# A change to a kernel

A Trainium2 kernel in raw Bass. Each change is traced through the code before it is run; then its result is given, and at the end why.

## The inputs

From the reference program:

~~~python
D_MODEL = 2048
BATCH = 1
SEQ = 512
DEPTH = 1
DEC_BATCH = 1
DEC_SEQ = 32
PAST_LEN = 512
CHUNK = 64
Q_BLOCK = 128
SB_HEAD_DIM = 128
SB_WIDTH = D_MODEL // 2
SB_HEADS = SB_WIDTH // SB_HEAD_DIM
RW_HEAD_DIM = 64
RW_WIDTH = D_MODEL // 2
RW_HEADS = RW_WIDTH // RW_HEAD_DIM
RW_DECAY_RANK = 64
RW_A_RANK = 64
RW_GATE_RANK = 128
RW_PROJ = 3 * RW_WIDTH + RW_DECAY_RANK + RW_A_RANK + RW_GATE_RANK
RW_SPLITS = [RW_WIDTH, 2 * RW_WIDTH, 3 * RW_WIDTH, 3 * RW_WIDTH + RW_DECAY_RANK,
             3 * RW_WIDTH + RW_DECAY_RANK + RW_A_RANK]
N_BRANCH = 2
IN_PROJ = 3 * SB_WIDTH + RW_PROJ + N_BRANCH * D_MODEL
IN_SPLITS = [SB_WIDTH, 2 * SB_WIDTH, 3 * SB_WIDTH, 3 * SB_WIDTH + RW_PROJ,
             3 * SB_WIDTH + RW_PROJ + D_MODEL]
PEER_HEADS = 8
PEER_NKEYS = 128
PEER_EXPERTS = PEER_NKEYS * PEER_NKEYS
PEER_QDIM = 256
PEER_HALF = PEER_QDIM // 2
PEER_TOPK = 16
PEER_TOKEN_BLOCK = 128
RMS_EPS = 1e-6
GN_EPS = 64e-5
~~~

The reference program's inputs, by name, type and shape:

~~~text
x_prompt: float32 [1, 512, 2048]
x_sample: float32 [1, 32, 2048]
cache_sb_k: float32 [1, 1, 512, 8, 128]
cache_sb_v: float32 [1, 1, 512, 8, 128]
state_rwkv_wkv: float32 [1, 1, 16, 64, 64]
state_rwkv_shift: float32 [1, 1, 1, 3328]
norm1_g: float32 [1, 2048]
w_in: float32 [1, 2048, 10496]
rw_mu: float32 [1, 3328]
rw_w0: float32 [1, 1024]
rw_w2: float32 [1, 64, 1024]
rw_a0: float32 [1, 1024]
rw_a2: float32 [1, 64, 1024]
rw_g2: float32 [1, 128, 1024]
rw_k_k: float32 [1, 1024]
rw_k_a: float32 [1, 1024]
rw_r_k: float32 [1, 16, 64]
rw_ln_g: float32 [1, 1024]
rw_ln_b: float32 [1, 1024]
w_branch_sb: float32 [1, 1024, 2048]
w_branch_rw: float32 [1, 1024, 2048]
w_out: float32 [1, 2048, 2048]
norm2_g: float32 [1, 2048]
peer_wq: float32 [1, 2048, 2048]
peer_k1: float32 [1, 128, 128]
peer_k2: float32 [1, 128, 128]
peer_u: float32 [1, 16384, 2048]
peer_v: float32 [1, 16384, 2048]
final_norm_g: float32 [2048]
~~~

## The kernel

This version passes the check below. Parts that the changes do not touch are left out, as marked.

~~~python
from contextlib import ExitStack
import numpy as np
import concourse.bass as bass
from concourse import mybir
F32 = mybir.dt.float32
F32R = mybir.dt.float32r
U32 = mybir.dt.uint32
I32 = mybir.dt.int32
ACT = mybir.ActivationFunctionType
ALU = mybir.AluOpType
AX_X = mybir.AxisListType.X
P = 128
D = 2048
KB = D // P
SEQ, DEC, PAST = 512, 32, 512
T = SEQ + DEC
H2 = T // 2
HEADS = 8
RW = 1024
PAIRS = RW // P
CH = 64
CHUNKS = SEQ // CH
# ... lines 23 to 28 left out
PH, NK, TOPK = 8, 128, 16
NEXP = NK * NK
TD = 416
# ... lines 32 to 38 left out
ZCOL = {3: 0, 1: 128, 2: 512, 0: 928}
# ... lines 40 to 43 left out
GBUF = 3
# ... lines 45 to 69 left out
class Sems:
    def __init__(self, nc, ctx):
        self.nc, self.ctx, self.known = nc, ctx, {}
    def __getitem__(self, name):
        if name not in self.known:
            self.known[name] = self.ctx.enter_context(self.nc.semaphore(name))
# ... lines 76 to 88 left out
class Stream:
    def __init__(self, S, raw, hi, lo, base=0):
        self.S, self.raw, self.hi, self.lo, self.base = S, raw, hi, lo, base
        self.loaded = [S["w_loaded0"], S["w_loaded1"]]
        self.hi_done, self.split_done, self.used = S["w_hi"], S["w_split"], S["w_used"]
    def phase(self, base):
        return Stream(self.S, self.raw, self.hi, self.lo, base)
# ... lines 96 to 99 left out
    def load(self, sp, src, c, per=0, i=0):
        sp.wait_ge(self.split_done, 2 * per * i + 2 * (self.base + c) + 2)
# ... lines 102 to 105 left out
    def split_hi(self, act, c, per=0, i=0):
        act.wait_ge(self.loaded[c % 2], per * 8 * i + 16 * ((self.base + c) // 2 + 1))
        act.wait_ge(self.used, 2 * per * i + 2 * (self.base + c) + 2)
        act.activation(self.hi[:, c % 2, :], self.raw[:, c % 2, :], ACT.Copy).then_inc(self.hi_done, 2)
    def split_lo(self, pool, c, per=0, i=0):
        pool.wait_ge(self.hi_done, 2 * per * i + 2 * (self.base + c) + 2)
        pool.tensor_tensor(self.lo[:, c % 2, :], self.raw[:, c % 2, :], self.hi[:, c % 2, :].bitcast(F32),
                           ALU.subtract).then_inc(self.split_done, 2)
    def half(self, t, c, h):
        return t[:, c % 2, :].rearrange("p (k e n) -> p k e n", k=2, e=2)[:, :, h, :]
    def split_hi_half(self, act, c, h):
        if h == 0:
            act.wait_ge(self.loaded[c % 2], 16 * ((self.base + c) // 2 + 1))
        act.wait_ge(self.used, 2 * (self.base + c) + h + 1)
        act.activation(self.half(self.hi, c, h), self.half(self.raw, c, h), ACT.Copy).then_inc(self.hi_done, 1)
    def split_lo_half(self, pool, c, h):
        pool.wait_ge(self.hi_done, 2 * (self.base + c) + h + 1)
        pool.tensor_tensor(self.half(self.lo, c, h), self.half(self.raw, c, h), self.half(self.hi, c, h).bitcast(F32),
                           ALU.subtract).then_inc(self.split_done, 1)
    def ready(self, pe, c, per=0, i=0, half=1):
        pe.wait_ge(self.split_done, 2 * per * i + 2 * (self.base + c) + 5 + half)
    def wait_used(self, eng, c, per=0, i=0, half=1):
        eng.wait_ge(self.used, 2 * per * i + 2 * (self.base + c) + 5 + half)
class Rows:
    def __init__(self, S, A, u_d, ui, uo, before, halves, per, iters, ui_slots, uo_slots):
        self.A, self.u_d, self.ui, self.uo, self.halves, self.per = A, u_d, ui, uo, halves, per
# ... lines 132 to 139 left out
        self.after = (self.first + steps // halves, self.turned0 + self.ni + steps,
                      [self.loaded0[b] + 16 * (steps // self.ni) if b < self.ni else self.loaded0[b] for b in range(4)], self.stored_at)
# ... lines 142 to 145 left out
    def load(self, sp, c, i=0):
# ... lines 147 to 156 left out
    def store(self, sp, c, i=0):
        sp.wait_ge(self.turned, self.per * i + (self.turned0 + c + 1 + self.ni))
        block = row(self.u_d, (self.per // self.halves) * i + (self.first + c // self.halves))
# ... lines 160 to 167 left out
def product(pe, pieces, w_hi, w_lo, x_hi, x_lo, blocks, first=True, last=True):
    blocks = list(range(blocks) if isinstance(blocks, int) else blocks)
    for k in blocks:
        for w, x in ((w_hi, x_hi), (w_hi, x_lo), (w_lo, x_hi)):
            for n, out in enumerate(pieces):
                a = first and k == blocks[0] and w is w_hi and x is x_hi
                z = last and k == blocks[-1] and w is w_lo
                mm = pe.matmul(out, w(k), x(k, n), start=a, stop=z)
        yield mm
def v_rows(A):
    return A["v"].rearrange("(g k p) (h n) -> g h p k n", k=2, p=P, h=2)
def build(nc, A, O):
    ctx = ExitStack()
    with ctx:
        S = Sems(nc, ctx)
        dram = lambda n, s: nc.dram_tensor(n, s, F32, kind="Internal").ap()
        gates_d = dram("gates_d", (2 * KB, P, T))
        o_d = dram("o_d", (KB, P, T))
        h_d = dram("h_d", (KB, P, T))
        g_d = dram("g_d", (GB_N, P, NK, GB_T))
        pre_d = dram("pre_d", (PRE, P, TD))
        u_d = dram("u_d", (NK, P, D))
        accs = ctx.enter_context(nc.psum_tensor("accs", [P, 4, 512], F32))
        acc = [accs[:, 2 * b:2 * b + 2, :] for b in range(2)]
        psS = ctx.enter_context(nc.psum_tensor("psS", [P, 2, 512], F32))
        psR = ctx.enter_context(nc.psum_tensor("psR", [P, 2, 512], F32))
        sball = lambda n, s, d=F32: ctx.enter_context(nc.sbuf_tensor(n, s, d))
# ... lines 195 to 201 stand in the diff
        base["experts"] = at
        with ExitStack() as front:
            sbf = lambda n, s, d=F32: front.enter_context(nc.sbuf_tensor(n, s, d))
            xh = sbf("xh", [P, KB, T], F32R)
            xl = sbf("xl", [P, KB, T], F32R)
            with ExitStack() as ctx1:
                X = ctx1.enter_context(nc.sbuf_tensor("X", [P, KB, T], F32))
                norm(nc, S, "n1", A, par, eps, psS, X, C_N1, src=lambda a, b: A["xT"][:, a:b, :], hi=xh, lo=xl, W=W,
                     ahead=[A["w_in"][0], A["w_in"][8]])
            rows = attention(nc, S, A, O, W.phase(0), [A["w_in"][48], A["w_in"][49]], acc, psS, psR, xh, xl, gates_d, o_d, u_d)
            rows = rwkv(nc, S, A, O, W.phase(base["rwkv"]), [A["w_br"][0], A["w_br"][1]], acc, psS, psR, xh, xl, par, eps, gates_d, o_d, u_d, rows)
        with ExitStack() as back:
            sbk = lambda n, s, d=F32: back.enter_context(nc.sbuf_tensor(n, s, d))
            hh, hl = sbk("hh", [P, KB, T], F32R), sbk("hl", [P, KB, T], F32R)
            load_h = lambda a, b: h_d[a:b].rearrange("k p t -> p k t")
            rows = mix(nc, S, A, W.phase(base["mix"]), [A["w_out"][0], A["w_out"][1]], acc, psS, psR, hh, hl, gates_d, o_d, u_d, rows)
            with ExitStack() as ctx2:
                X = ctx2.enter_context(nc.sbuf_tensor("X2", [P, KB, T], F32))
                out_projection(nc, S, A, W.phase(base["out"]), [A["w_q"][0], A["w_q"][1]], acc, psS, hh, hl, X, u_d, rows)
                norm(nc, S, "n2", A, par, eps, psS, X, C_N2, hi=hh, lo=hl, keep=load_h)
            IDX, GT = sbk("IDX", [P, P], U32), sbk("GT", [P, P])
# ... lines 223 to 229 stand in the diff
def norm(nc, S, tag, A, par, eps, ps, X, gain, src=None, hi=None, lo=None, out=None, W=None, ahead=(), keep=None):
    with ExitStack() as ctx:
        sb = lambda n, s, d=F32: ctx.enter_context(nc.sbuf_tensor(tag + n, s, d))
        SQ, RS, XT, ones = sb("SQ", [P, 2, T]), sb("RS", [P, T]), sb("XT", [P, 4, T]), sb("ones", [P, P])
        sem = lambda n: S[tag + n]
        block = ctx.enter_context(nc.Block())
        @block.sync
        def _(sp):
            if src is not None:
                for q in range(4):
# ... lines 240 to 242 left out
            for c, unit in enumerate(ahead):
                W.load(sp, unit, c)
            if keep is not None:
# ... lines 246 to 248 left out
            if out is not None:
# ... lines 250 to 255 left out
        def _(act):
            for k in range(0 if keep is not None else KB):
                if src is not None and k % 4 == 0:
                    act.wait_ge(sem(f"loaded{k // 4}"), 16)
                if k >= 2:
                    act.wait_ge(sem("summed"), k - 1)
                act.activation(SQ[:, k % 2, :], X[:, k, :], ACT.Square).then_inc(sem("square"), 1)
            if keep is None:
                act.wait_ge(sem("summed"), KB)
            act.wait_ge(sem("set"), 3 if tag == "n1" else 1)
            act.activation(RS[:, :].rearrange("p (h t) -> p h t", h=2), ps[:, :, 0:H2], ACT.Sqrt,
                           bias=eps[:, 0:1], scale=1.0 / D).then_inc(sem("square"), 1)
            for c in range(len(ahead)):
                W.split_hi(act, c)
            if hi is not None:
                for k in range(KB):
                    act.wait_ge(sem("scaled"), k + 2)
                    act.activation(hi[:, k, :], XT[:, k % 4, :], ACT.Copy).then_inc(sem("hi"), 1)
        def split_lo(eng, k):
            eng.wait_ge(sem("hi"), k + 1)
            eng.tensor_tensor(lo[:, k, :], XT[:, k % 4, :], hi[:, k, :].bitcast(F32), ALU.subtract).then_inc(sem(f"lo{k % 2}"), 1)
# ... lines 277 to 287 left out
        def _(pe):
# ... lines 289 to 291 left out
            for k in range(0 if keep is not None else KB):
# ... lines 293 to 296 left out
                mm.then_inc(sem("summed"), 1)
        @block.vector
        def _(dve):
# ... lines 300 to 305 left out
            dve.wait_ge(sem("square"), 1 if keep is not None else KB + 1)
            dve.reciprocal(RS[:, :], RS[:, :]).then_inc(sem("scaled"), 1)
            dve.wait_ge(sem("scaled"), 1)
            for k in range(KB + 2):
                if k < KB:
                    if k >= 4 and hi is not None:
                        dve.wait_ge(sem(f"lo{k % 2}"), (k - 4) // 2 + 1)
# ... lines 313 to 319 left out
def row(t, k):
    return t[k] if isinstance(k, int) else t[bass.ds(k, 1)].rearrange("a p n -> (a p) n")
def unit_product(pe, W, c, acc, xh, xl, per=0, i=0):
# ... lines 323 to 326 left out
def dense_product(pe, W, c, out, xh, xl, per=0, i=0):
# ... lines 328 to 331 left out
def attention(nc, S, A, O, W, ahead, acc, psS, psR, xh, xl, gates_d, o_d, u_d):
    with ExitStack() as ctx:
# ... lines 334 to 340 left out
        UI, UO = sb("at_UI", [P, 2, D]), sb("at_UO", [P, 2, D])
        TURNS = AT_ROWS // HEADS
        R = Rows(S, A, u_d, lambda b: UI[:, b, :], lambda b: UO[:, b, :], None, 1, TURNS, HEADS, 2, 2)
# ... lines 344 to 346 left out
        def z_at(kb, q0=None):
            b = bank_of[kb]
            lo = ZCOL[kb] - zcols[b].start
# ... lines 350 to 389 left out
        def _(pe):
# ... lines 391 to 393 left out
            with pe.Fori(0, HEADS) as i:
# ... lines 395 to 421 left out
                pe.transpose(psR[0:DEC, 1, 0:P], VT[:, SEQ:T], cst["ident"][:, :]).then_inc(S["vt_ready"], 1)
# ... lines 423 to 445 left out
        def _(act):
# ... lines 447 to 451 left out
            with act.Fori(0, HEADS) as i:
                act.wait_ge(S["at_o_read"], i + 1)
                act.wait_ge(S["kv_stored"], 32 * i + 16)
                for u, (dst, scale) in enumerate(((QT, SM_SCALE), (KT, 1.0), (VT, 1.0))):
                    W.wait_used(act, u, UNITS, i)
                    act.activation(dst[:, 0:T].rearrange("p (h t) -> p h t", h=2), acc[u % 2][:, :, 0:H2], ACT.Copy,
                                   scale=scale).then_inc(S["at_acc_free"], 1)
# ... lines 459 to 469 left out
                act.activation(NA[:, :], NA[:, :], ACT.Exp, scale=-1.0).then_inc(S["act_sp"], 1)
# ... lines 471 to 480 left out
                act.activation(VTM[0:DEC, 4, :], psR[0:DEC, 1, 0:P], ACT.Copy).then_inc(S["vtm_evac"], 1)
# ... lines 482 to 490 left out
            act.wait_ge(S["kv_stored"], 32 * HEADS + 16)
            act.wait_ge(S["gate_stored"], 16 * HEADS + 16)
            act.wait_ge(S["o_stored"], 16 * HEADS + 16)
        @block.vector
        def _(dve):
# ... lines 496 to 498 left out
            with dve.Fori(0, HEADS) as i:
# ... lines 500 to 503 left out
                for n, b in enumerate("ABC"):
                    ch(dve.scalar_tensor_tensor(SPL[:, zcols[b]], zbank[b], 0.0, NA[:, zcols[b]], ALU.max, ALU.add), wait=False)
# ... lines 506 to 523 left out
def rwkv(nc, S, A, O, W, ahead, acc, psS, psR, xh, xl, par, eps, gates_d, o_d, u_d, before):
    with ExitStack() as ctx:
# ... lines 526 to 546 left out
        LTR, MTR = sb("LTR", [P, 9, 2, CH]), sb("MTR", [P, 9, 2, CH])
# ... lines 548 to 550 left out
        UO = sb("rw_UO", [P, 2, D // 2])
# ... lines 552 to 555 left out
        TURNS = 2 * RW_ROWS // PAIRS
        R = Rows(S, A, u_d, lambda b: (LTR.rearrange("p a b n -> p (a b n)"), MTR.rearrange("p a b n -> p (a b n)"),
# ... lines 558 to 619 left out
        def _(pe):
# ... lines 621 to 634 left out
            with pe.Fori(0, PAIRS) as i:
                def gates():
# ... lines 637 to 703 left out
                for n, slots in ((4, range(0, 4)), (5, range(4, 8)), (6, (8,))):
                    slot(n)
                    pass_waits()
                    at = 256 if n == 6 else 0
# ... lines 708 to 801 left out
                last = chain + CHUNKS
# ... lines 803 to 818 left out
        def _(act):
# ... lines 820 to 824 left out
            def evacuate(c, per, i, ready):
# ... lines 826 to 828 left out
                act.activation(EX[:, S0 + 1:S0 + 1 + DEC], acc[c % 2][:, 1, SEQ - H2:H2], ACT.Copy).then_inc(S["rw_acc_free"], 1)
# ... lines 830 to 839 left out
            def gate(i, u):
# ... lines 841 to 843 left out
                act.activation(both(GB[:, :]), acc[c % 2][:, :, 0:H2], ACT.Sigmoid).then_inc(S["rw_acc_free"], 1)
                act.wait_ge(S["rw_acc_free"], UNITS * i + c + 3)
                act.dma_start(gates_d[bass.ds(3 * i + GATE0 + u, 1)].rearrange("a p n -> (a p) n"), GB[:, :]).then_inc(S["rw_gate_stored"], 16)
            with act.Fori(0, PAIRS) as i:
# ... lines 848 to 859 left out
                act.activation(PP[:, :], CC[:, :], ACT.Exp, scale=-KAPPA).then_inc(S["rw_decay"], 1)
                act.activation(SG[:, :], SG[:, :], ACT.Exp, scale=-KAPPA).then_inc(S["rw_decay"], 1)
                act.wait_ge(S["rw_decay"], 4 * i + 1)
                act.activation(CC[:, :], CC[:, :], ACT.Exp, scale=KAPPA).then_inc(S["rw_decay"], 1)
# ... lines 864 to 866 left out
                act.activation(T1[:, :], KM[:, 0:E], ACT.Square, scale=col("k_k")).then_inc(S["rw_square"], 1)
# ... lines 868 to 871 left out
                for t in range(5):
                    act.wait_ge(S["rw_tm"], 5 * i + t + 1)
                    if t == 0:
                        for b in (2, 3):
                            act.wait_ge(R.stored[b], 64 * (TURNS // 4) * i + (R.stored0[b] + 64 * (TURNS // 4) + 64))
# ... lines 877 to 887 left out
                act.activation(both(SG[:, :]), psS[:, :, 0:EH], ACT.Sqrt, bias=eps[:, 1:2],
                               scale=1.0 / CH).then_inc(S["rw_s_free"], 1)
# ... lines 890 to 892 left out
                act.dma_start(o_d[bass.ds(HEADS + i, 1), :, 0:SEQ].rearrange("a p n -> (a p) n"), RM[:, 0:SEQ]).then_inc(S["rw_stored"], 16)
                act.dma_start(o_d[bass.ds(HEADS + i, 1), :, SEQ:T].rearrange("a p n -> (a p) n"), RM[:, S0:S0 + DEC]).then_inc(S["rw_stored"], 16)
# ... lines 895 to 898 left out
            act.wait_ge(S["rw_gate_stored"], 48 * PAIRS + 16)
            act.wait_ge(S["rw_stored"], 64 * PAIRS + 32)
        @block.vector
        def _(dve):
# ... lines 903 to 913 left out
            def mix(ch, dst, mu, at, ready):
# ... lines 915 to 922 left out
            with dve.Fori(0, PAIRS) as i:
# ... lines 924 to 990 left out
                rs(dve.tensor_tensor(tt18, tt18, over(eye, 18), ALU.add), wait=False)
# ... lines 992 to 1016 left out
                for q in range(2):
                    ps = ready(p + 5 + q)
                    o = chunks(AR[:, 1, 0:SEQ], q)
                    rs(dve.tensor_tensor(o, o, slots(ps[:, 0:256], 4), ALU.add), wait=False)
                    read(dve.tensor_copy(chunks(AR[:, 0, 0:SEQ], q), slots(ps[:, 256:512], 4)))
                for q in range(2):
                    ps = ready(p + 7 + q)
                    rs(dve.tensor_tensor(DI[:, q:8:2, :], slots(ps[:, 0:256], 4), over(eye, 4), ALU.add), wait=False)
# ... lines 1025 to 1030 left out
                rs(dve.tensor_tensor(AR[:, 1, smp], AR[:, 1, smp], ps[:, 0:DEC], ALU.add), wait=False)
                rs(dve.tensor_copy(AR[:, 0, smp], ps[:, 64:64 + DEC]), wait=False)
                rs(dve.tensor_tensor(DI[:, 8, :], ps[:, 128:192], eye, ALU.add), wait=False)
# ... lines 1034 to 1036 left out
                for c in range(CHUNKS):
                    ps = ready(chain + c)
                    if c == 0:
                        rs(dve.scalar_tensor_tensor(SF[:, :], ps[:, CH:2 * CH], send, K0[:, 8, :], ALU.mult, ALU.add), wait=False)
                        rs(dve.tensor_tensor(YY[:, S0:S0 + DEC], ps[:, 2 * CH:2 * CH + DEC], AR[:, 0, S0:S0 + DEC], ALU.add), wait=False)
# ... lines 1042 to 1050 left out
                dve.scalar_tensor_tensor(both(T1[:, :]), psS[:, :, 0:EH], -1.0 / CH, both(YY[:, :]), ALU.mult,
                                         ALU.add).then_inc(S["rw_s_free"], 1)
# ... lines 1053 to 1060 left out
def mix(nc, S, A, W, ahead, acc, psS, psR, mh, ml, gates_d, o_d, u_d, before):
    with ExitStack() as ctx:
# ... lines 1063 to 1065 left out
        N = 2
        flat_of = OF.rearrange("p a t -> p (a t)")
        part = lambda n: lambda b: flat_of[:, n * (D // 2):(n + 1) * (D // 2)]
        R = Rows(S, A, u_d, part(0), part(1), before, 2, N, KB // N, 1, 1)
# ... lines 1070 to 1073 left out
        def _(sp):
# ... lines 1075 to 1078 left out
            def block_pair(i, last):
                for u in range(N):
                    sp.wait_ge(S["mx_sum"], N * i + u + 1)
                    for g in range(2):
                        sp.dma_start(G[:, u, g, :], row(gates_d, N * i + u + KB * g)).then_inc(S[f"mx_gates{u}"], 16)
# ... lines 1084 to 1124 left out
        def _(dve):
# ... lines 1126 to 1131 left out
            with dve.Fori(0, KB // N) as i:
                for u in range(N):
# ... lines 1134 to 1140 left out
                    dve.tensor_tensor(MX[:, u, :], g[:, 0, :], g[:, 1, :], ALU.add).then_inc(S["mx_sum"], 1)
# ... lines 1142 to 1147 left out
def out_projection(nc, S, A, W, ahead, acc, psS, mh, ml, X, u_d, before):
    with ExitStack() as ctx:
        sb = lambda n, s, d=F32: ctx.enter_context(nc.sbuf_tensor(n, s, d))
        SQ, ones = sb("wo_SQ", [P, 2, T]), sb("wo_ones", [P, P])
        UI, UO = sb("wo_UI", [P, 3, D]), sb("wo_UO", [P, 3, D])
        N = 2
        R = Rows(S, A, u_d, lambda b: UI[:, b, :], lambda b: UO[:, b, :], before, 1, 3, KB // N, 3, 3)
# ... lines 1155 to 1208 left out
        def _(dve):
# ... lines 1210 to 1214 left out
            with dve.Fori(0, KB // N) as i:
                for u in range(N):
# ... lines 1217 to 1220 left out
                    dve.tensor_tensor(h, acc[u][:, :, 0:H2], h, ALU.add).then_inc(S["wo_sum"], 1)
def retrieval(nc, S, A, W, ahead, acc, psS, psR, hh, hl, IT, IDX, GT, pre_d):
    with ExitStack() as ctx:
# ... lines 1224 to 1227 left out
        V, I = sb("V", [P, 5, 2, TOPK]), sb("I", [P, 5, 2, TOPK], U32)
# ... lines 1229 to 1235 left out
        N = 2
# ... lines 1237 to 1244 left out
        def _(sp):
# ... lines 1246 to 1253 left out
            def blocks(i, last):
                for u in range(2):
                    W.load(sp, ahead[u] if last else row(A["u"], N * i + u + 2), U0 + u + 2, N, i)
                for u in range(2):
                    sp.wait_ge(S["tk_q"], N * i + U0 + u + 3)
                    sp.dma_start(row(pre_d, N * i + u), GEL[:, u, :]).then_inc(S[f"tk_kept{u}"], 16)
# ... lines 1260 to 1262 left out
            for u in range(2):
                sp.wait_ge(S[f"tk_kept{u}"], 16 * (TAIL // 2) + 16)
# ... lines 1265 to 1304 left out
        def _(act):
# ... lines 1306 to 1310 left out
            with act.Fori(0, PH) as i:
                for u in range(N):
                    W.wait_used(act, u, N, i)
                    act.activation(halves(QT[:, u, :]), acc[u][:, :, 0:H2], ACT.Copy).then_inc(S["tk_q"], 1)
# ... lines 1315 to 1320 left out
            def blocks(i):
                for u in range(2):
                    W.wait_used(act, U0 + u, N, i)
                    act.wait_ge(S[f"tk_kept{u}"], 16 * i + 16)
                    act.activation(GEL[:, u, :], acc[u][:, 0, 0:TD], ACT.Gelu).then_inc(S["tk_q"], 1)
# ... lines 1326 to 1338 left out
        def _(dve):
# ... lines 1340 to 1347 left out
            with dve.Fori(0, PH) as i:
# ... lines 1349 to 1368 left out
                for t in range(5):
                    n = rows(t)
                    add = dve.tensor_tensor(ca[0:n, t], V[0:n, t, 0, :].unsqueeze(2).to_broadcast([n, TOPK, TOPK]),
# ... lines 1372 to 1374 left out
                best16(lambda t: CA[0:rows(t), t, :], lambda t: CA2[0:rows(t), t, :], best,
                       lambda t, n: POS[0:rows(t), t, eight(n)], list(range(5)))
# ... lines 1377 to 1381 left out
                row = iota[:, 0:TOPK].unsqueeze(1).to_broadcast([P, TOPK, TOPK])
                for u, o in ((0, CA), (1, CA2)):
                    for t in range(5):
                        o3 = o[:, t, :].rearrange("p (k a) -> p k a", a=TOPK)
                        eq = dve.tensor_tensor(o3, PHF[:, t, u, :].unsqueeze(2).to_broadcast([P, TOPK, TOPK]), row, ALU.is_equal)
# ... lines 1387 to 1394 left out
                for u, o in ((0, CA), (1, CA2)):
                    got = dve.tensor_reduce(OUT[:, u, :, bass.ds(i, 1), :].rearrange("p t a k -> p t (a k)"),
                                            o.rearrange("p t (k a) -> p t k a", a=TOPK), AX_X, ALU.add)
# ... lines 1398 to 1401 left out
            flat = [P, 5 * PH, TOPK]
# ... lines 1403 to 1407 left out
            dve.tensor_reduce(total, g, AX_X, ALU.add).then_inc(S["tk_gate"], 1)
            dve.wait_ge(S["tk_gate"], 2)
            dve.reciprocal(total, total).then_inc(S["tk_gate"], 1)
            dve.wait_ge(S["tk_gate"], 3)
            dve.tensor_tensor(g, g, total.unsqueeze(2).to_broadcast(flat), ALU.mult).then_inc(S["tk_gate"], 1)
            picked = lambda a: OUT[:, a, 3].rearrange("p h k -> p (h k)")
            dve.scalar_tensor_tensor(IDX[:, :], picked(0), float(NK), picked(1), ALU.mult, ALU.add)
            dve.wait_ge(S["tk_gate"], 4)
            dve.tensor_copy(GT[:, :], picked(2)).then_inc(S["tk_gather"], 1)
# ... lines 1417 to 1424 stand in the diff
        iota = sb("gm_iota", [P, P])
        ONE = sb("ONE", [P, 3, 4, 2, P])
        STG = sb("STG", [P, 2, NK, GB_T])
        GEL = sb("GEL", [P, 2, TD])
        QUADS, N = GB_T // 4, 4
        STEPS = [2, 2, 3, 2, 3, 2, 3, 2, 3, 2, 3, 2, 3]
        ITER = GB_N // 2
        MIDDLE = QUADS // 2
        bank = lambda q: (psS, psR)[q % 4 // 2][:, q % 2, :]
# ... lines 1434 to 1437 left out
        def _(sp):
            sp.dma_start(iota[:, :], A["cst"][:, CST_AT["iota"][0]:CST_AT["iota"][0] + P]).then_inc(S["gm_cst"], 16)
            def token_block(i, par, last):
                for u in range(2):
                    c = 2 * par + u
                    W.load(sp, ahead[u] if last else row(A["u"], N * i + c + 2 + TAIL), c + 2, N, i)
                for u in range(2):
                    c = 2 * par + u
                    sp.wait_ge(S["gm_gelu"], N * i + c + 3)
                    sp.dma_start(row(pre_d, N * i + c + TAIL), GEL[:, u, :]).then_inc(S[f"gm_kept{u}"], 16)
                sp.wait_ge(S["gm_evac"], QUADS * (2 * i + par + 1) + 4)
                sp.dma_start(g_d[bass.ds(2 * i + par, 1)].rearrange("a p n t -> (a p) (n t)"),
# ... lines 1450 to 1455 left out
            for n in range(2):
                sp.wait_ge(S[f"gm_stored{n}"], 16 * ITER + 16)
                sp.wait_ge(S[f"gm_kept{n}"], 16 * GB_N + 16)
# ... lines 1459 to 1464 left out
        def _(dve):
            dve.wait_ge(S["gm_cst"], 16)
            with dve.Fori(0, GB_N) as i:
# ... lines 1468 to 1475 left out
        def _(pe):
            pe.sem_inc(S["gm_summed"], 3)
            with pe.Fori(0, ITER) as i:
# ... lines 1479 to 1486 left out
                for par in range(2):
                    for q in range(QUADS):
# ... lines 1489 to 1493 left out
                        for _ in range(STEPS[q]):
                            next(background)
                next(background, None)
        @block.scalar
        def _(act):
# ... lines 1499 to 1503 left out
            def token_block(i, par):
                def unit_done(u):
                    c = 2 * par + u
                    W.wait_used(act, c, N, i)
                    act.wait_ge(S[f"gm_kept{u}"], 16 * (2 * i + par) + 16)
                    act.activation(GEL[:, u, :], acc[c % 2][:, 0, 0:TD], ACT.Gelu).then_inc(S["gm_gelu"], 1)
                    W.split_hi(act, c + 2, N, i)
                act.wait_ge(S[f"gm_stored{par}"], 16 * i + 16)
                for q in range(QUADS):
# ... lines 1513 to 1515 left out
                    if q == MIDDLE:
                        unit_done(0)
                unit_done(1)
# ... lines 1519 to 1521 left out
def experts(nc, S, A, W, accs, psS, psR, H, load_h, hh, hl, IDX, GT, g_d, pre_d, u_d):
    with ExitStack() as ctx:
        sb = lambda n, s, d=F32: ctx.enter_context(nc.sbuf_tensor(n, s, d))
        G = sb("Ge", [P, 2, GB_N, 2, GB_T])
        GE = sb("GE", [P, 2, TD])
        chi, clo = sb("chi", [P, 2, 2, TD], F32R), sb("clo", [P, 2, 2, TD], F32R)
        R, Y = sb("R", [P, GBUF, D]), sb("Y", [P, D])
        HD, identr = sb("HD", [P, P]), sb("identr", [P, P], F32R)
        GROUPS = NK // 2
        N = 8
        v_units = v_rows(A)
# ... lines 1533 to 1550 stand in the diff
        def _(sp):
            def u_unit(c, i, k):
                W.load(sp, row(A["u"], k), c, N, i)
            def v_unit(c, i, group, half, per=N):
                src = v_units[group, half] if isinstance(group, int) else v_units[bass.ds(group, 1), half].rearrange("g p k n -> (g p) k n")
                W.load(sp, src, c, per, i)
            def gates(group, slot, count):
                sp.wait_ge(S["ex_coef"], count)
                src = g_d.rearrange("b p n t -> p b n t")
                if isinstance(group, int):
                    a = src[:, :, 2 * group:2 * group + 2, :]
                else:
                    a = src[:, :, bass.ds(2 * group, 2), :]
                sp.dma_start(G[:, slot].rearrange("p b n t -> p b (n t)"), a.rearrange("p b n t -> p b (n t)")).then_inc(S[f"ex_gates{slot}"], 16)
            def kept(group):
                for k in range(2):
                    sp.wait_ge(S["ex_gelu"], 2 * group + k + 1)
                    sp.dma_start(GE[:, k, :], row(pre_d, 2 * group + k)).then_inc(S[f"ex_kept{k}"], 16)
            a, w = CST_AT["ident"]
# ... lines 1570 to 1585 stand in the diff
                        W.load(sp, A["u"][PRE + h], C0 + h)
            with sp.Fori(0, FIRST // 2 - 1) as i:
                first_groups(i)
            first_groups(FIRST // 2 - 1, True)
            def groups(i, part=2):
                g = FIRST + 2 * i
                u_unit(C0 + 2, i, 2 * g + 2)
                u_unit(C0 + 3, i, 2 * g + 3)
                gates(g + 1, 1, 2 * g + 2)
                v_unit(C0 + 4, i, g, 0)
                v_unit(C0 + 5, i, g, 1)
                if part == 2:
                    u_unit(C0 + 6, i, 2 * g + 4)
                    u_unit(C0 + 7, i, 2 * g + 5)
                    gates(g + 2, 0, 2 * g + 4)
                c = C0 + (8 if part == 2 else 6)
                v_unit(c, i, g + 1, 0)
                v_unit(c + 1, i, g + 1, 1)
# ... lines 1604 to 1607 left out
        def _(pool):
            issued = [0]
            def gather(count):
                for _ in range(count):
                    n = issued[0]
                    if n == len(gathers):
                        return
                    kind, s = gathers[n]
                    pool.wait_ge(S["gx_done"], n + 1)
                    pool.indirect_dma_start(R[:, n % GBUF, :], None, u_d.rearrange("m e d -> (m e) d") if kind == "u" else A["v"],
                                            bass.IndirectOffsetOnAxis(IDX[:, s:s + 1], 0)).then_inc(S[f"gx_loaded{n % GBUF}"], 16)
                    issued[0] += 1
            def lo(c, h):
                if c < UNITS:
                    W.split_lo_half(pool, c, h)
# ... lines 1623 to 1661 stand in the diff
                    mm.then_inc(W.used, 1)
            def v_products(c, i, par, half, group, per=N):
# ... lines 1664 to 1681 stand in the diff
            for k in range(KB):
                for q in range(4):
                    out, one = accs[:, q, 32 * k:32 * k + 32], identr[:, 32 * q:32 * q + 32]
                    pe.matmul(out, hh[:, k, TD:T], one, start=k == 0, stop=False, skip_group_check=True)
                    mm = pe.matmul(out, hl[:, k, TD:T], one, start=False, stop=True, skip_group_check=True)
            mm.then_inc(S["ex_x"], 1)
            u_products(C0 + 1, 0, PRE + 1)
            def groups(i, part=2):
                g = FIRST + 2 * i
                u_products(C0 + 2, i, 2 * g + 2)
                u_products(C0 + 3, i, 2 * g + 3)
                v_products(C0 + 4, i, 0, 0, g)
                v_products(C0 + 5, i, 0, 1, g)
                if part == 2:
                    u_products(C0 + 6, i, 2 * g + 4)
                    u_products(C0 + 7, i, 2 * g + 5)
                else:
                    pe.wait_ge(S["gx_done"], GBUF + len(gathers))
                    for k in range(KB):
                        mm = pe.transpose(accs[:, k // 4, k % 4 * P:(k % 4 + 1) * P], Y[:, k * P:(k + 1) * P], identr[:, :].bitcast(F32))
                    mm.then_inc(S["ex_yt"], 1)
                c = C0 + (8 if part == 2 else 6)
                v_products(c, i, 1, 0, g + 1)
                v_products(c + 1, i, 1, 1, g + 1)
# ... lines 1706 to 1709 left out
        def _(act):
            act.sem_inc(S["ex_gelu"], 2)
            act.wait_ge(S["ex_cst"], 16)
            act.activation(identr[:, :], Y[:, 0:P], ACT.Copy).then_inc(S["ex_ident"], 1)
            def kept(count):
                g, k = count // 2, count % 2
                act.wait_ge(S[f"ex_kept{k}"], 16 * g + 16)
                act.wait_ge(S["ex_coef"], count + 1)
                act.activation(u_bank(count), GE[:, k, :], ACT.Copy).then_inc(S["ex_gelu"], 1)
            def coef_hi(count):
                act.wait_ge(S["ex_prod"], count + 1)
                act.activation(chi[:, count // 2 % 2, count % 2, :], u_bank(count), ACT.Copy).then_inc(S["ex_chi"], 1)
# ... lines 1722 to 1736 stand in the diff
                        a = act.activation(HD[:, m:m + 1], HD[:, m:m + 1], ACT.Copy, scale=GT[:, m:m + 1])
                    a.then_inc(S["gx_coef"], 1)
            for count in range(2):
                kept(count)
# ... lines 1741 to 1772 stand in the diff
            dve.sem_inc(S["ex_added"], 4)
            dve.sem_inc(S["gx_done"], GBUF)
            dve.wait_ge(S["ex_ident"], 1)
            def scale(count):
                par, k = count // 2 % 2, count % 2
                if k == 0:
                    dve.wait_ge(S[f"ex_gates{par}"], 16 * (count // 4) + 16)
                dve.wait_ge(S["ex_gelu"], count + 3)
                x = u_bank(count).rearrange("p (b t) -> p b t", b=GB_N)
                dve.tensor_tensor(x, x, G[:, par, :, k, :], ALU.mult).then_inc(S["ex_prod"], 1)
            def coef_lo(count):
# ... lines 1784 to 1791 stand in the diff
                        dve.wait_ge(S["ex_v"], 12 * group + 6 * half + d - d // 4 + 1)
# ... lines 1793 to 1813 stand in the diff
                        dve.wait_ge(S["gx_done"], GBUF + gathers.index(("v", x - 1)) + 1)
                        dve.scalar_tensor_tensor(Y[:, :], r, HD[:, x:x + 1], Y[:, :], ALU.mult, ALU.add).then_inc(S["gx_done"], 1)
            def coefficients(g):
                for count in (2 * g, 2 * g + 1):
                    scale(count)
                for count in (2 * g, 2 * g + 1):
                    coef_lo(count)
            coefficients(0)
            for g in range(FIRST):
# ... lines 1823 to 1849 stand in the diff
                dve.tensor_tensor(h, accs[:, b, :].rearrange("p (k t) -> p k t", k=4), h, ALU.add)
            add(0, UNITS - 2, GROUPS - 1)
            add(1, UNITS - 1, GROUPS - 1)
def layout(x):
    c = np.ascontiguousarray
    f = lambda a: np.asarray(a)
    def blocks(w):
        k, n = w.shape
        return c(w.reshape(k // P, P, n // P, P).transpose(2, 1, 0, 3).reshape(n // P, P, k))
    def cols(v):
        return v.reshape(-1, P).T
    A = {}
# ... lines 1862 to 1865 left out
    A["cv"] = c(f(x["cache_sb_v"])[0, 0].reshape(4, P, HEADS, P).transpose(2, 1, 0, 3))
    w2a2 = np.concatenate([f(x["rw_w2"])[0], f(x["rw_a2"])[0]], axis=0)
    A["lora"] = c(np.stack([w2a2, f(x["rw_g2"])[0]], axis=1).reshape(P, 2, PAIRS, P).transpose(2, 0, 1, 3))
    A["s0T"] = c(f(x["state_rwkv_wkv"])[0, 0].transpose(0, 2, 1).reshape(PAIRS, P, CH))
    mu = f(x["rw_mu"])[0]
    per = {"mu_r": mu[0:RW], "mu_k": mu[RW:2 * RW], "mu_v": mu[2 * RW:3 * RW], "w0": x["rw_w0"][0],
           "a0": x["rw_a0"][0], "k_k": x["rw_k_k"][0], "k_a": x["rw_k_a"][0],
           "r_k": f(x["rw_r_k"])[0].reshape(-1), "ln_g": x["rw_ln_g"][0], "ln_b": x["rw_ln_b"][0]}
    pairs = np.stack([cols(f(per[n])) for n in PAR], axis=2).reshape(P, PAIRS * NPAR)
# ... lines 1875 to 1885 left out
OUTS = {"kT": (HEADS, P, T), "vT": (HEADS, P, T), "wkvp": (PAIRS, P, CH), "wkvs": (PAIRS, P, CH), "shift": (P, 26, 2), "yT": (P, KB, T)}
def kernel(**inputs):
# ... lines 1888 to 1891 left out
    A = {n: nc.dram_tensor("in_" + n, a.shape, F32, kind="ExternalInput").ap() for n, a in arrays.items()}
    O = {n: nc.dram_tensor("out_" + n, s, F32, kind="ExternalOutput").ap() for n, s in OUTS.items()}
# ... lines 1894 to 1902 left out
~~~

## The check

Each version is built for the chip and then run in the instruction-level simulator with its race detector on. The run must end, and the outputs must be finite and agree with the reference within bounds. A version can fail by a data race, a semaphore race, a deadlock, NaN or inf, wrong values, a read of memory that it has not written, or a refusal by the build. The simulator fills memory that was never written with NaN and refuses most reads of bytes that still belong to an earlier tile.

## Change 1, to the kernel above

~~~diff
--- before.py
+++ after.py
@@ -195,7 +195,7 @@
         par = sball("par", [P, NCOL])
         eps = sball("eps", [P, 2])
         W = Stream(S, sball("raw", [P, 2, D]), sball("whi", [P, 2, D], F32R), sball("wlo", [P, 2, D], F32R))
-        counts = {"attention": 4 * HEADS, "rwkv": 6 * PAIRS + 2, "mix": KB, "out": KB, "retrieval": 2 * PH + TAIL, "gates": PRE - TAIL}
+        counts = {"attention": 4 * HEADS, "rwkv": 6 * PAIRS + 2, "mix": KB, "out": KB, "retrieval": 2 * PH + TAIL, "gates": 2 * GB_N}
         base, at = {}, 0
         for name, count in counts.items():
             base[name], at = at, at + count
@@ -223,7 +223,7 @@
             with ExitStack() as picks:
                 IT = picks.enter_context(nc.sbuf_tensor("IT", [P, 3, TD], F32))
                 retrieval(nc, S, A, W.phase(base["retrieval"]), [A["u"][TAIL], A["u"][TAIL + 1]], acc, psS, psR, hh, hl, IT, IDX, GT, pre_d)
-                gate_matrix(nc, S, A, W.phase(base["gates"]), [v_rows(A)[0, 0], v_rows(A)[0, 1]], acc, psS, psR, hh, hl, IT, g_d, pre_d)
+                gate_matrix(nc, S, A, W.phase(base["gates"]), [A["u"][PRE - 2], A["u"][PRE - 1]], acc, psS, psR, hh, hl, IT, g_d, pre_d)
             H = sbk("H", [P, KB, T])
             experts(nc, S, A, W.phase(base["experts"]), accs, psS, psR, H, load_h, hh, hl, IDX, GT, g_d, pre_d, u_d)
             norm(nc, S, "nf", A, par, eps, psS, H, C_NF, out=O["yT"])
@@ -1417,8 +1417,9 @@
             dve.wait_ge(S["tk_gather"], 1)
 GB_T = 52
 GB_N = TD // GB_T
-TAIL = 8
-PRE = TAIL + 2 * GB_N
+TAIL = 10
+START = 2
+PRE = TAIL + 2 * GB_N + START
 def gate_matrix(nc, S, A, W, ahead, acc, psS, psR, hh, hl, IT, g_d, pre_d):
     with ExitStack() as ctx:
         sb = lambda n, s, d=F32: ctx.enter_context(nc.sbuf_tensor(n, s, d))
@@ -1533,18 +1534,22 @@
         block = ctx.enter_context(nc.Block())
         FIRST = PRE // 2
         ITER = (GROUPS - FIRST) // 2 - 1
-        C0 = 2 * FIRST
+        C0 = START + 2 * FIRST
         UNITS = C0 + 2 + N * ITER + 6
         u_bank = lambda c: psS[:, c % 2, 0:TD]
-        v_bank = lambda d, per: psR[:, d % 2, 0:TD] if per == N else accs[:, d % 4, 0:TD]
+        v_banks = [psR[:, 0, 0:TD], psR[:, 1, 0:TD], psS[:, 0, 0:TD]]
+        v_bank = lambda d, per: v_banks[d % 3] if per == N else accs[:, d % 4, 0:TD]
+        early = R[:, 2, 0:2 * TD].rearrange("p (k t) -> p k t", k=2)
         gathers, phases = [], []
         dotted = summed = 0
         for j in range(GROUPS - FIRST):
-            known = dotted
-            nv = min(known - summed, 2 + j % 2 if dotted < P else 5)
-            nu = min(5 - nv, P - dotted)
-            phases.append((dotted, nu, summed, nv, len(gathers)))
-            gathers += [("v", summed + n) for n in range(nv)] + [("u", dotted + n) for n in range(nu)]
+            in_u, in_v = 4, 2 if j else 0
+            nv = min(dotted - summed, 3 if dotted < P else in_u + in_v)
+            nu = min(in_u + in_v - nv, P - dotted)
+            us, vs = [("u", dotted + n) for n in range(nu)], [("v", summed + n) for n in range(nv)]
+            order = us[:1] + vs + us[1:]
+            phases.append((order[:in_u], order[in_u:], len(gathers)))
+            gathers += order
             dotted, summed = dotted + nu, summed + nv
         assert dotted == P and summed == P, (dotted, summed)
         @block.sync
@@ -1570,16 +1575,23 @@
             kept(0)
             gates(0, 0, 1)
             sp.dma_start(Y[:, 0:P], A["cst"][:, a:a + w]).then_inc(S["ex_cst"], 16)
+            for h in range(2):
+                v_unit(2 + h, 0, 0, h)
+            for k in range(START):
+                sp.wait_ge(S["ex_early"], k + 1)
+                sp.dma_start(row(pre_d, PRE - START + k), early[:, k, :]).then_inc(S["ex_early_kept"], 16)
             def first_groups(i, last=False):
+                if last:
+                    sp.wait_ge(S["ex_early_kept"], 16 * START)
                 kept(2 * i + 1)
                 gates(2 * i + 1, 1, 4 * i + 2)
                 for h in range(2):
-                    v_unit(2 + h, i, 2 * i + 1, h, 4)
+                    v_unit(START + 2 + h, i, 2 * i + 1, h, 4)
                 if not last:
                     kept(2 * i + 2)
                     gates(2 * i + 2, 0, 4 * i + 4)
                     for h in range(2):
-                        v_unit(4 + h, i, 2 * i + 2, h, 4)
+                        v_unit(START + 4 + h, i, 2 * i + 2, h, 4)
                 else:
                     gates(FIRST, 0, 2 * FIRST)
                     for h in range(2):
@@ -1623,39 +1635,33 @@
             for c in range(2, C0 + 2):
                 for h in range(2):
                     lo(c, h)
-                if c == 2:
+                if c == 6:
+                    pool.wait_ge(S["ex_early_kept"], 16 * START)
                     gather(GBUF)
-            gather(1)
-            lo(C0 + 2, 0)
-            gather(1)
-            lo(C0 + 2, 1)
-            gather(1)
-            lo(C0 + 3, 0)
-            gather(1)
-            lo(C0 + 3, 1)
-            gather(1)
-            for g in range(FIRST, GROUPS - 1):
-                c = C0 + 2 + 4 * (g - FIRST) + 2
-                gather(1)
-                lo(c, 0)
-                gather(1)
-                lo(c, 1)
-                gather(1)
-                lo(c + 1, 0)
-                gather(1)
-                lo(c + 1, 1)
-                gather(1)
-                for n in range(2):
-                    for h in range(2):
-                        lo(c + 2 + n, h)
+            for j, (in_u, in_v, _) in enumerate(phases):
+                c = C0 + 2 if j == 0 else C0 + 4 * j
+                for h in range(4):
+                    lo(c + h // 2, h % 2)
+                    gather(1 if h < len(in_u) else 0)
+                if j == 0:
+                    continue
+                lo(c + 2, 0)
+                gather(1 if in_v else 0)
+                lo(c + 2, 1)
+                lo(c + 3, 0)
+                gather(len(in_v) - 1 if in_v else 0)
+                lo(c + 3, 1)
             assert issued[0] == len(gathers)
         @block.tensor
         def _(pe):
-            def u_products(c, i, count):
-                pe.wait_ge(S["ex_coef"], count + 1)
+            def u_products(c, i, count=None):
+                if count is not None:
+                    pe.wait_ge(S["ex_coef"], count + 1)
+                    if c % 2 == 0:
+                        pe.wait_ge(S["ex_added"], 8 * count - 13)
                 for h in range(2):
                     W.ready(pe, c, N, i, h)
-                    for mm in product(pe, [u_bank(c)], lambda k: W.hi[:, c % 2, k * P:(k + 1) * P], lambda k: W.lo[:, c % 2, k * P:(k + 1) * P],
+                    for mm in product(pe, [psR[:, c % 2, 0:TD] if count is None else u_bank(c)], lambda k: W.hi[:, c % 2, k * P:(k + 1) * P], lambda k: W.lo[:, c % 2, k * P:(k + 1) * P],
                                       lambda k, n: hh[:, k, 0:TD], lambda k, n: hl[:, k, 0:TD],
                                       [*range(4 * h, 4 * h + 4), *range(4 * h + 8, 4 * h + 12)], first=h == 0, last=h == 1):
                         pass
@@ -1664,18 +1670,23 @@
                 if half == 0:
                     pe.wait_ge(S["ex_coef"], 2 * group + 4)
                 for d in range(8):
-                    n = 16 * group + 8 * half + d
+                    at = 8 * half + d
+                    n = 16 * group + at
                     if d % 4 == 0:
                         W.ready(pe, c, per, i, d // 4)
-                    pe.wait_ge(S["ex_added"], n + (3 if per == N else 1))
+                    if per == N and at == 2:
+                        pe.wait_ge(S["ex_coef"], 2 * group + 5)
+                    pe.wait_ge(S["ex_added"], n + 1 if per != N else n + 2 if at >= 3 else n - at + 4)
                     w = lambda t: lambda k: t[:, c % 2, k * 1024 + d * P:k * 1024 + (d + 1) * P]
                     x = lambda t: lambda k, n: t[:, par, k, :]
-                    for mm in product(pe, [v_bank(d, per)], w(W.hi), w(W.lo), x(chi), x(clo), 2):
+                    for mm in product(pe, [v_bank(at, per)], w(W.hi), w(W.lo), x(chi), x(clo), 2):
                         pass
                     mm.then_inc(W.used if d % 4 == 3 else S["ex_v"], 1)
+            for k in range(START):
+                u_products(k, 0)
             with pe.Fori(0, FIRST // 2) as i:
                 for c in range(4):
-                    v_products(c, i, c // 2, c % 2, 2 * i + c // 2, 4)
+                    v_products(START + c, i, c // 2, c % 2, 2 * i + c // 2, 4)
             u_products(C0, 0, PRE)
             pe.wait_ge(S["ex_added"], 16 * FIRST + 4)
             pe.wait_ge(S["ex_ident"], 1)
@@ -1722,15 +1733,19 @@
             def unit_done(c, gelu=False):
                 if c + 2 < UNITS:
                     W.split_hi_half(act, c + 2, 0)
+                if c < START:
+                    W.wait_used(act, c)
+                    act.activation(early[:, c, :], psR[:, c, 0:TD], ACT.Gelu).then_inc(S["ex_early"], 1)
                 if gelu:
                     W.wait_used(act, c)
                     act.activation(u_bank(c), u_bank(c), ACT.Gelu).then_inc(S["ex_gelu"], 1)
                 if c + 2 < UNITS:
                     W.split_hi_half(act, c + 2, 1)
             def gather_gelu(j):
-                s, n, _, nv, at = phases[j]
-                if n:
-                    act.wait_ge(S["gx_done"], GBUF + at + nv + n)
+                dots = [x for kind, x in phases[j][0] + phases[j][1] if kind == "u"]
+                if dots:
+                    s, n = dots[0], len(dots)
+                    act.wait_ge(S["gx_done"], GBUF + gathers.index(("u", dots[-1])) + 1)
                     act.activation(HD[:, s:s + n], HD[:, s:s + n], ACT.Gelu).then_inc(S["gx_gelu"], 1)
                     act.wait_ge(S["gx_gelu"], j + 1)
                     for m in range(s, s + n):
@@ -1741,32 +1756,32 @@
             act.wait_ge(S["ex_gates0"], 16)
             for q in range(4):
                 act.dma_start(H[:, 4 * q:4 * q + 4, :], load_h(4 * q, 4 * q + 4)).then_inc(S[f"ex_h{q}"], 16)
+            unit_done(0)
             for count in range(2):
                 coef_hi(count)
+            unit_done(1)
             for g in range(FIRST):
                 if g + 1 < FIRST:
                     for count in (2 * g + 2, 2 * g + 3):
                         kept(count)
                     for count in (2 * g + 2, 2 * g + 3):
                         coef_hi(count)
-                unit_done(2 * g)
-                unit_done(2 * g + 1)
+                unit_done(START + 2 * g)
+                unit_done(START + 2 * g + 1)
             unit_done(C0, True)
             coef_hi(PRE)
             unit_done(C0 + 1, True)
+            gather_gelu(0)
+            coef_hi(PRE + 1)
             for g in range(FIRST, GROUPS - 1):
                 c = C0 + 2 + 4 * (g - FIRST)
-                coef_hi(2 * g + 1)
                 unit_done(c, True)
-                if g == FIRST:
-                    gather_gelu(0)
                 coef_hi(2 * g + 2)
                 unit_done(c + 1, True)
+                coef_hi(2 * g + 3)
                 unit_done(c + 2)
+                unit_done(c + 3)
                 gather_gelu(g + 1 - FIRST)
-                if g == GROUPS - 2:
-                    coef_hi(2 * g + 3)
-                unit_done(c + 3)
         @block.vector
         def _(dve):
             dve.sem_inc(S["ex_coef"], 2)
@@ -1784,8 +1799,8 @@
                 par, k = count // 2 % 2, count % 2
                 dve.wait_ge(S["ex_chi"], count + 1)
                 dve.tensor_tensor(clo[:, par, k, :], u_bank(count), chi[:, par, k, :].bitcast(F32), ALU.subtract).then_inc(S["ex_coef"], 1)
-            def add(half, c, group, per=N):
-                for d in range(8):
+            def add(half, c, group, per=N, at=0, to=8):
+                for d in range(at, to):
                     if per != N and d % 4 == 0:
                         dve.wait_ge(S[f"ex_h{2 * half + d // 4}"], 16)
                     if d % 4 < 3:
@@ -1793,21 +1808,18 @@
                     else:
                         W.wait_used(dve, c, half=d // 4)
                     h = H[:, 8 * half + d, 0:TD]
-                    dve.tensor_tensor(h, v_bank(d, per), h, ALU.add).then_inc(S["ex_added"], 1)
+                    dve.tensor_tensor(h, v_bank(8 * half + d, per), h, ALU.add).then_inc(S["ex_added"], 1)
             def rows_of(j, a, b):
-                s, nu, t, nv, at = phases[j]
-                for m in range(a, min(b, nu + nv)):
+                in_u, in_v, at = phases[j]
+                for m, (kind, x) in list(enumerate(in_u + in_v))[a:b]:
                     n = at + m
                     r = R[:, n % GBUF, :]
                     dve.wait_ge(S[f"gx_loaded{n % GBUF}"], 16 * (n // GBUF) + 16)
-                    if m >= nv:
-                        x = s + m - nv
+                    if kind == "u":
                         dve.tensor_tensor_reduce(r, r, accs.rearrange("p b n -> p (b n)"), 1.0, 0.0, ALU.mult, ALU.add,
                                                  HD[:, x:x + 1]).then_inc(S["gx_done"], 1)
                     else:
-                        x = t + m
-                        if m == 0:
-                            dve.wait_ge(S["gx_coef"], 1 + max(p for p in range(j) if phases[p][1] and phases[p][0] <= t + nv - 1))
+                        dve.wait_ge(S["gx_coef"], 1 + next(p for p in range(j) if ("u", x) in phases[p][0] + phases[p][1]))
                         if x == 0:
                             dve.tensor_scalar(Y[:, :], r, HD[:, 0:1], None, ALU.mult).then_inc(S["gx_done"], 1)
                             continue
@@ -1823,27 +1835,29 @@
                 if g + 1 < FIRST:
                     coefficients(g + 1)
                 for h in range(2):
-                    add(h, 2 * g + h, g, 4)
+                    add(h, START + 2 * g + h, g, 4)
             scale(PRE)
             dve.wait_ge(S["ex_x"], 1)
             rows_of(0, 0, 1)
             coef_lo(PRE)
-            rows_of(0, 1, 5)
+            rows_of(0, 1, 4)
+            scale(PRE + 1)
+            coef_lo(PRE + 1)
             for g in range(FIRST, GROUPS - 1):
                 j, c = g + 1 - FIRST, C0 + 2 + 4 * (g - FIRST)
-                scale(2 * g + 1)
-                rows_of(j, 0, 1)
-                coef_lo(2 * g + 1)
-                rows_of(j, 1, 3)
+                rows_of(j, 0, 3)
                 scale(2 * g + 2)
                 rows_of(j, 3, 4)
                 coef_lo(2 * g + 2)
+                scale(2 * g + 3)
+                add(0, c + 2, g, to=2)
+                coef_lo(2 * g + 3)
+                add(0, c + 2, g, at=2, to=5)
                 rows_of(j, 4, 5)
-                add(0, c + 2, g)
-                if g == GROUPS - 2:
-                    scale(2 * g + 3)
-                    coef_lo(2 * g + 3)
-                add(1, c + 3, g)
+                add(0, c + 2, g, at=5)
+                add(1, c + 3, g, to=2)
+                rows_of(j, 5, 6)
+                add(1, c + 3, g, at=2)
             dve.wait_ge(S["ex_yt"], 1)
             for b in range(4):
                 h = H[:, 4 * b:4 * b + 4, TD:T]
~~~

### Trace

1. Hunks in order.
 - `counts["gates"]` becomes `2 * GB_N`, and the `ahead` units of `gate_matrix` become `A["u"][PRE-2]` and `[PRE-1]`.
 - `TAIL` 8 to 10, new `START` = 2, `PRE` = 10+16+2 = 28 (it was 24). This sizes `pre_d`.
 - `experts` constants: `C0 = START + 2*FIRST`, `v_banks` (psR0, psR1, psS0), `early` inside `R[:, 2]`, and a new `phases` layout.
 - Sync: v units moved by START, early rows stored to `pre_d`, semaphores `ex_early` and `ex_early_kept`.
 - Pool: gather pacing reordered around `lo`.
 - PE: START `u_products` into psR; new waits on `ex_added` and `ex_coef`; bank chosen by `at`.
 - Act: early GELU, and `coef_hi` and `gather_gelu` moved.
 - DVE: `add` in pieces, `rows_of` by kind, and the schedule of `scale`, `coef_lo` and `add` reordered.

2. Constants. TD = 416 and GB_T = 52 give GB_N = 8. FIRST = 14, GROUPS = 64, ITER = 50//2-1 = 24, C0 = 30, UNITS = 30+2+192+6 = 230. Gates count 16 equals the old PRE-TAIL. Retrieval keeps rows 0..9 and `gate_matrix` loads `N*i+c+2+TAIL` and stores rows 10..25. Units 26 and 27 are then loaded ahead as expert units 0 and 1. Every base stays even, so unit parity holds.

3. Are rows 26 and 27 of `pre_d` written before they are read? Act writes `early[:, c]` and increments `ex_early`; sync waits `k+1` and stores. The only read of them is `kept(13)`, in the call with `last=True`, behind `sp.wait_ge(S["ex_early_kept"], 16 * START)` = 32. Two DMAs share that semaphore, but only the full 32 is waited for, so both have landed. Pool's `gather(GBUF)` reuses R slot 2 only after the same 32. Both questions close on those waits.

4. Can the start stall? Sync issues `kept(0)`, the gates, the identity and v units 2 and 3 before it waits on `ex_early`. PE's units 0 and 1 are split already. Act passes `unit_done(0)`: unit 2 is loaded and unit 0 used. `coef_hi(0)` and `(1)` need `ex_prod`, which DVE gives from the first gates. `unit_done(1)` follows. No cycle.
 PE writes psR0 and psR1 here and Act reads them. The next psR writes are v products at unit C0+4, whose `W.ready` depends on hi splits that Act issues after the early reads; ScalarE's queue is strict FIFO by the Trainium skill's PSUM page. That closes the reuse.

5. First stage units. PE uses `START + c` with per = 4 and i = 0..6, units 2..29. Sync loads `START+2+h` and `START+4+h` plus 4i: at i = 0, units 4, 5 for group 1 and 6, 7 for group 2; at i = 6, units 28, 29 for group 13. DVE adds with `START + 2*g + h`. All agree. `v_bank(at, 4)` is accs[at%4], since 8*half is a multiple of 4.

6. Phases by hand. j = 0: u0..u3. j = 1: u4, v0, v1, v2, u5, u6. In the middle each phase takes three of each; before j = 42, dotted = 127 and summed = 123. j = 42: u127, v123..v125. j = 43: v126, v127. The later ones are empty, and the assertion holds. Every v row comes from an earlier phase's u, so `next(p for p in range(j) ...)` finds one. `gx_gelu` and `gx_coef` rise once for each of phases 0..42, in step with `j + 1` and `1 + p`.

7. Gather pacing. Three gathers run ahead; gather n waits `gx_done >= n+1`, that is row n-3 finished. Phase 0 adds n = 3..6, needing rows 0..3. DVE does row 0, `coef_lo(28)`, rows 1..3. Row 3 needs gather 3, which needs row 0 and `lo(32, 0)`, fed by `unit_done(30)`. Phase 1's row 4 is gather 4, which needs row 1. v0 needs `gather_gelu(0)`, placed before `coef_hi(29)`, whose input is not needed by rows 0..3. No cycle appears.

8. The shared bank psS0. v positions at = 2, 5, 8, 11, 14 use it. Before v(g), PE writes u(2g+2) there. The `at == 2` wait is `ex_coef >= 2*group + 5`: initial 2 plus counts 0..2g+2, which is 2g+5. The old contents are therefore consumed.
 For the next u, count 2g+4, the wait is `8*count - 13` = 16g+19, initial 4 plus 16g+15 adds, so at = 14 is read. For at >= 3, `n + 2` means adds 0..n-3 are done, the former user of the same bank. For at = 0..2 the value is 16*group+4, all earlier groups added. The bank reuse is ordered.

9. A middle trip, g = 20. PE issues at 0 and 1, then waits 45. DVE does rows 0..2, `scale(42)`, row 3, `coef_lo(42)` (reaching 45), `scale(43)`, adds 0 and 1, `coef_lo(43)`. Act gives `coef_hi(42)` after `unit_done(c, True)`. Here a later group's coefficient exists, so the wait is met.

10. Does the same wait have a provider on the last trip? Tail call: g = FIRST + 2*24 = 62, with u counts 126 and 127, v(62), the transposes, then `v_products(c, i, 1, 0, g + 1)` with group = 63 and the default per = N.
 At half 0, `ex_coef >= 2*63+4` = 130. At d = 2, `if per == N and at == 2: pe.wait_ge(S["ex_coef"], 2 * group + 5)` asks for 131.

11. Count every `ex_coef` increment. `dve.sem_inc(S["ex_coef"], 2)` gives 2; each `coef_lo` gives 1. Calls: `coefficients(0..13)` cover counts 0..27, then 28 and 29, then 2g+2 and 2g+3 for g = 14..62, counts 30..127. That is 128 calls, total 130. The tail of DVE is the `ex_yt` wait, the four H additions, and `add(0, UNITS - 2, GROUPS - 1)` and `add(1, ...)`; none calls `coef_lo`. No printed Act, Pool, Sync or PE line increments `ex_coef`. The 130 also matches the half-0 wait exactly, which confirms the total.

12. Consequence. PE stops before at = 2 of group 63, wanting 131 against 130. DVE's `add(0, 228, 63)` takes d = 0 and 1, then waits for an `ex_v` increment that only the stopped product would give. Nothing can advance.

13. Remaining places. v(62)'s wait is 129, met by count 126. The transposes wait for GBUF plus all gathers; every row is done by phase 43. On-chip tensors do not grow, and `early` needs 832 of R's 2048 columns. The early GELU reads PSUM and writes fp32 SBUF, legal for ScalarE.

14. Weighing. The early-row store, the bank sharing and the gather order all close. The guard for psS0 assumes that a following u unit always occupies the bank, and group 63 has none, so its wait exceeds the final semaphore value on every schedule. The forecast is a hang in the last group's products.

Verdict before the run: it deadlocks (chance of passing: 3 in 100).

### Result

The version deadlocked.

~~~text
DeadlockException: Deadlock detected!
simulate(): machine quiescent with 17 timeline(s) still parked — deadlock:
  core 0 I-12074: parked on SemWait { wait: SyncWait { sync_type: semaphore, id: 221, ant_name: Some("ex_coef"), wait_mode: sem_ge_imm, wait_value: Some(131), wait_reg: None }, receive_overhead_ns: 12 }
  core 0 I-17558: parked on SemWait { wait: SyncWait { sync_type: semaphore, id: 232, ant_name: Some("ex_v"), wait_mode: sem_ge_imm, wait_value: Some(759), wait_reg: None }, receive_overhead_ns: 7 }
  core 0 I-17591: parked on SemWait { wait: SyncWait { sync_type: semaphore, id: 97, ant_name: Some("barrier_Pool_Activation_PE_DVE_SP_release"), wait_mode: sem_ge_imm, wait_value: Some(1), wait_reg: None }, receive_overhead_ns: 4 }
[cut]
~~~

## Trying a fix

Steps 10 to 12 already found this fault: I-12074 is PE's `at == 2` wait for group 63, wanting `ex_coef` at 131 where 130 is the final value, and `ex_v` at 759 = 12 * 63 + 3 is DVE's wait for the product held behind it. The wait must go only where no later u unit exists.

~~~diff
--- before.py
+++ after.py
@@ -1667,5 +1667,5 @@
                         pass
                     mm.then_inc(W.used, 1)
-            def v_products(c, i, par, half, group, per=N):
+            def v_products(c, i, par, half, group, per=N, u_before=True):
                 if half == 0:
                     pe.wait_ge(S["ex_coef"], 2 * group + 4)
@@ -1675,5 +1675,5 @@
                     if d % 4 == 0:
                         W.ready(pe, c, per, i, d // 4)
-                    if per == N and at == 2:
+                    if per == N and at == 2 and u_before:
                         pe.wait_ge(S["ex_coef"], 2 * group + 5)
                     pe.wait_ge(S["ex_added"], n + 1 if per != N else n + 2 if at >= 3 else n - at + 4)
@@ -1713,5 +1713,5 @@
                     mm.then_inc(S["ex_yt"], 1)
                 c = C0 + (8 if part == 2 else 6)
-                v_products(c, i, 1, 0, g + 1)
+                v_products(c, i, 1, 0, g + 1, u_before=part == 2)
                 v_products(c + 1, i, 1, 1, g + 1)
             with pe.Fori(0, ITER) as i:
~~~

Only group 63 drops the wait. Its last u user of psS0 is count 126, consumed at `ex_coef` 129, and the half-0 wait for 130 covers that. The wait for `ex_added` at 1012 covers position 14 of group 62. Groups 14 to 62 keep the guard. The remaining risk is a fault after the hang, in the last adds or the final norm, or in values never compared; the counts there agree, so passing is likely. Chance of passing: 88 in 100.

The patched version passed the check.

The run confirms that the hang is gone and the outputs agree; the patched version was not run on a chip. The patch cures the fault and gives up no overlap or part of the change. That only group 63 is called with `u_before` false rests on left-out calls, though the `else` branch with the transposes points to it.

## Why change 1 failed

A `wait_ge` above the final value of a semaphore that only rises, as `ex_coef` does here, never passes. That comes from the code's arithmetic and the message. A chip would hang too: the Trainium skill's page on debugging hangs lists unsatisfiable semaphore waits as a cause.

Before the change, late v products used only `psR` and u units only `psS`, so the `ex_added` wait of `n + 3` alone guarded the v banks and no v product waited on a coefficient of the next group.

The trace in hindsight. The forecast of a hang was right, by the right cause; steps 10 to 12 decided it and hold.

The calls that place group 63 in the tail stand in left-out lines. Step 10 took them from `g = FIRST + 2 * i` with ITER = 24, and the message's values agree with that. What steps 4, 7 and 8 found on start-up, gather pacing and bank sharing is supported by the patched version, which passed the simulator with only this wait dropped for the last group. That pass settles nothing about a chip.

To carry over. When a change adds a wait that borrows the next group's progress to guard a newly shared bank, compute its value for the last group and compare it with the semaphore's final count.
